# A change to a kernel

A Trainium2 kernel in raw Bass. Each change is traced through the code before it is run; then its result is given, and at the end why.

## The inputs

From the reference program:

~~~python
D_MODEL = 2048
BATCH = 1
SEQ = 256
DEPTH = 1
DEC_BATCH = 8
DEC_SEQ = 4
PAST_LEN = 2048
PAGE_SIZE = 128
HEAD_DIM = 128
NSA_WIDTH = D_MODEL // 2
NSA_HEADS = NSA_WIDTH // HEAD_DIM
NSA_KV_HEADS = 2
HPG = NSA_HEADS // NSA_KV_HEADS
KV_WIDTH = NSA_KV_HEADS * HEAD_DIM
CMP_BLOCK = 32
CMP_STRIDE = 16
SEL_BLOCK = 64
N_SELECT = 16
WINDOW = 512
FORCE_BONUS = 1e4
SEL_QBLOCK = 32
WIN_QBLOCK = 128
RWKV_WIDTH = D_MODEL - NSA_WIDTH
RWKV_HEAD_DIM = 64
RWKV_HEADS = RWKV_WIDTH // RWKV_HEAD_DIM
DECAY_LORA = 64
ICLR_LORA = 64
GATE_LORA = 128
GN_EPS = 64e-5
MIX_WIDTH = NSA_WIDTH + RWKV_WIDTH
N_GROUPS = 4
EXPERTS_PER_GROUP = 8
N_EXPERTS = N_GROUPS * EXPERTS_PER_GROUP
EXPERT_TOP_K = 2
D_EXPERT = 512
MOE_BLOCK = 64
NORM_EPS = 1e-6
NEG_INF = -1e30
Q_OFF = 0
CMP_OFF = Q_OFF + NSA_WIDTH
SLC_OFF = CMP_OFF + 2 * KV_WIDTH
WIN_OFF = SLC_OFF + 2 * KV_WIDTH
RKV_OFF = WIN_OFF + 2 * KV_WIDTH
GATE_OFF = RKV_OFF + 3 * RWKV_WIDTH
IN_WIDTH = GATE_OFF + 3 * NSA_HEADS
~~~

The reference program's inputs, by name, type and shape:

~~~text
x_prompt: float32 [1, 256, 2048]
x_sample: float32 [8, 4, 2048]
c_prompt: float32 [1, 2048]
c_sample: float32 [8, 2048]
cache_cmp_kv: float32 [1, 160, 128, 2, 2, 128]
cache_slc_kv: float32 [1, 160, 128, 2, 2, 128]
page_table: int32 [8, 16]
state_win_kv: float32 [1, 8, 512, 2, 2, 128]
state_wkv: float32 [1, 8, 16, 64, 64]
state_shift: float32 [1, 8, 2048]
w_ada: float32 [1, 2048, 12288]
b_ada: float32 [1, 12288]
norm1: float32 [1, 2048]
w_in: float32 [1, 2048, 5656]
cmp_k_w1: float32 [1, 32, 128, 128]
cmp_k_pe: float32 [1, 32, 128]
cmp_k_w2: float32 [1, 128, 128]
cmp_v_w1: float32 [1, 32, 128, 128]
cmp_v_pe: float32 [1, 32, 128]
cmp_v_w2: float32 [1, 128, 128]
mu_rkv: float32 [1, 3072]
mu_wag: float32 [1, 3, 2048]
decay_w0: float32 [1, 1024]
decay_w1: float32 [1, 2048, 64]
decay_w2: float32 [1, 64, 1024]
iclr_a0: float32 [1, 1024]
iclr_a1: float32 [1, 2048, 64]
iclr_a2: float32 [1, 64, 1024]
gate_g1: float32 [1, 2048, 128]
gate_g2: float32 [1, 128, 1024]
k_k: float32 [1, 1024]
k_a: float32 [1, 1024]
r_k: float32 [1, 16, 64]
ln_x_w: float32 [1, 1024]
ln_x_b: float32 [1, 1024]
w_out: float32 [1, 2048, 2048]
norm2: float32 [1, 2048]
w_router_group: float32 [1, 2048, 4]
b_router_group: float32 [1, 4]
w_router_expert: float32 [1, 2048, 32]
b_router_expert: float32 [1, 32]
w_gate: float32 [1, 32, 2048, 512]
w_up: float32 [1, 32, 2048, 512]
w_down: float32 [1, 32, 512, 2048]
norm_f: float32 [2048]
~~~

## The kernel

This version passes the check below. Parts that the changes do not touch are left out, as marked.

~~~python
from contextlib import ExitStack
import concourse.bass as bass
from concourse import mybir
F32 = mybir.dt.float32
I32 = mybir.dt.int32
ALU = mybir.AluOpType
ACT = mybir.ActivationFunctionType
AX = mybir.AxisListType
P = 128
D = 2048
KT = D // P
TP = 256
# ... lines 13 to 39 left out
class Chain:
# ... lines 41 to 50 left out
    def leave(self, count):
        assert self.n == self.per, self.n
        self.base, self.n = self.start + count * self.per, 0
    def settle(self):
        self.base, self.n = self.base + self.n, 0
def persistent(nc, ctx):
# ... lines 57 to 61 left out
    k.bank = [ctx.enter_context(nc.psum_tensor(f"bank{i}", [P, 512], F32)) for i in range(8)]
    k.steps = Steps(k.sem("dve_step"))
    k.s_norm = [k.sem("norm_" + n) for n in ("squared", "summed", "rooted")]
    k.ident = k.sb("ident", [P, P])
    k.ones = k.sb("ones", [P, P])
# ... lines 67 to 75 left out
def phase_start(k, A):
# ... lines 77 to 82 left out
    with ExitStack() as c:
# ... lines 84 to 124 left out
        with nc.Block() as block:
# ... lines 126 to 219 left out
            def _(pool):
                pool.memset(k.ident[:, :], 0.0).then_inc(s_const, 1)
                pool.memset(k.ones[:, :], 1.0).then_inc(s_const, 1)
# ... lines 223 to 230 left out
                pool.affine_select(out=k.ident[:, :], in_=k.ident[:, :], compare_op=ALU.not_equal, fill=1.0,
# ... lines 232 to 237 left out
            def _(pe):
                pe.wait_ge(s_const, 10)
                pe.wait_ge(s_par, 16 * 13)
                pe.transpose(k.bank[0][:, 0:104], stage[0][0:104, :], k.ident[0:104, 0:104])
                pe.transpose(k.bank[0][:, 104:176], stage[1][0:72, :], k.ident[0:72, 0:72])
                pe.transpose(k.bank[0][:, 176:272], stage[2][0:96, :], k.ident[0:96, 0:96]).then_inc(s_parT, 1)
                pe.wait_ge(s_silu, 1)
                for t in range(KT):
                    ins = pe.transpose(k.bank[1][:, t * NC:(t + 1) * NC], c_act[:, t * P:(t + 1) * P],
                                       k.ident[0:NC, 0:NC])
                ins.then_inc(s_cT, 1)
                pe.wait_ge(s_ready, 3)
                def pe_bias():
# ... lines 251 to 253 left out
                    for i in range(2):
                        ins = pe.transpose(k.bank[6][:, i * CB:(i + 1) * CB], pe_rows[:, i, :], k.ident[0:CB, 0:CB])
# ... lines 256 to 264 left out
                    for i in range(2):
                        ins = pe.matmul(k.bank[6][:, i:i + 1], bias_part[:, i * P:(i + 1) * P], k.ones[:, 0:1], start=True, stop=True)
# ... lines 267 to 282 left out
                def pages(b, lo, hi):
                    for pg in range(lo, hi):
# ... lines 285 to 288 left out
                        for j in range(4):
                            ins = pe.transpose(k.bank[2 + pg % 2][:, j * P:(j + 1) * P],
                                               raw[pg // PG][:, pg % PG, j * P:(j + 1) * P], k.ident[:, :])
# ... lines 292 to 335 left out
            def _(dve):
# ... lines 337 to 343 left out
                dve.tensor_reduce(k.stack[:, :], k.ident[:, :].rearrange("p (j m) -> p m j", j=4), AX.X, ALU.add).then_inc(s_ready, 1)
# ... lines 345 to 402 left out
def phase_norm1(k, A):
    nc = k.nc
    Q = 4
    tmp = k.rkvT[:, 0:KT, 0:NT]
    with ExitStack() as c:
# ... lines 408 to 411 left out
        with nc.Block() as block:
# ... lines 413 to 424 left out
            def _(pe):
                def summed(t):
                    pe.wait_ge(s_q, t + 1)
                    return pe.matmul(k.bank[4][:, 0:NT], k.ones[:, :], tmp[:, t, :], start=(t == 0), stop=(t == KT - 1))
                for i in range(3):
                    pe.wait_ge(k.s_x[i], (16, 16, 32)[i])
                for t in range(KT):
                    if t >= 4:
                        pe.wait_ge(s_c, t - 3)
                    for i in range(3):
                        ins = pe.transpose(k.bank[t % 4][:, i * P:(i + 1) * P], k.x_in[i][:, t * P:(t + 1) * P], k.ident[:, :])
# ... lines 436 to 442 left out
            def _(act):
# ... lines 444 to 450 left out
                for t in range(KT):
                    act.wait_ge(s_n, t // Q + 1)
                    act.activation(k.hT[:, t, 0:TP], tmp[:, t, 0:TP], ACT.Identity, bias=k.mod[:, t, 0:1], scale=g[:, t, 0:1])
            @block.vector
            def _(dve):
# ... lines 456 to 464 left out
                for q in range(KT // Q):
                    tiles = slice(q * Q, (q + 1) * Q)
                    dve.tensor_tensor(tmp[:, tiles, :], k.xT[:, tiles, :], rstd[:, :].unsqueeze(1).to_broadcast([P, Q, NT]),
                                      ALU.mult).then_inc(s_n, 1)
                dve.wait_ge(s_n, KT // Q)
# ... lines 470 to 476 left out
def phase_in(k, A):
# ... lines 478 to 489 left out
    with ExitStack() as c:
        sb = lambda name, shape, dt=F32: k.sb(name, shape, dt, c)
        w, hT, bank = k.w_in, k.hT, k.bank
        wg = sb("w_in_gate", [P, KT, 32])
        low = [sb("low_wa", [P, NT]), sb("low_g", [P, NT])]
# ... lines 495 to 511 left out
        with nc.Block() as block:
# ... lines 513 to 536 left out
            def _(pe):
# ... lines 538 to 549 left out
                def last_turned():
                    pe.wait_ge(s_lc, 2)
                    for t in range(KT):
                        ins = pe.transpose(bank[4 + t // 4][0:NC, (t % 4) * P:(t % 4 + 1) * P], last[:, t, :], k.ident[:, :])
# ... lines 554 to 568 left out
                def high(m):
# ... lines 570 to 575 left out
                    pe.matmul(bank[4 + m % 4][:, 0:NT], w2[i][:, t * P:(t + 1) * P], low[i // 2][rows, :], start=True,
# ... lines 577 to 598 left out
                def branch_gates_turned():
                    pe.wait_ge(s_gc, 1)
                    for i, (at, n) in enumerate(ROWS):
                        ins = pe.matmul(bank[5][0:n, 32 * i:32 * i + 32], low[0][:, at:at + n], k.stack[:, :], start=True, stop=True)
                    ins.then_inc(s_g, 1)
                def states_turned():
# ... lines 605 to 608 left out
                    for pair in range(NB // 2):
                        for t in range(RT):
                            ins = pe.transpose(bank[2 * pair + t // 4][:, (t % 4) * P:(t % 4 + 1) * P],
                                               k.state_rows[pair][:, t * P:(t + 1) * P], k.ident[:, :])
# ... lines 613 to 634 left out
            def _(act):
# ... lines 636 to 638 left out
                def low_activated():
                    act.wait_ge(s_l, 2)
                    act.activation(low[0][0:64, :], bank[4][0:64, 0:NT], ACT.Tanh)
                    act.copy(low[0][64:128, :], bank[4][64:128, 0:NT]).then_inc(s_act, 1)
                    act.activation(low[1][:, :], bank[5][:, 0:NT], ACT.Sigmoid).then_inc(s_act, 1)
# ... lines 644 to 662 left out
                for j in range(N_T):
# ... lines 664 to 681 left out
                    elif j == 42:
                        act.wait_ge(s_g, 1)
                        act.copy(low[0][:, :], bank[4][:, 0:NT]).then_inc(s_gc, 1)
# ... lines 685 to 778 left out
                    if 25 <= j < 33:
                        normed(j - 25)
                    if 31 <= j < 39:
                        bonus(j - 31)
                for pair in range(NB // 2):
                    dve.wait_ge(s_turned, pair + 1)
                    dve.tensor_copy(k.s0[:, 4:8, 2 * pair:2 * pair + 2, :].rearrange("p t b i -> p t (b i)"),
                                    bank[2 * pair + 1][:, :].rearrange("p (t n) -> p t n", t=4)).then_inc(s_s0[1], 1)
HT = 16
CL = 32
N_CHUNK = TP // CL
def scan_buffers(k, c):
    sb = lambda name, shape, dt=F32: k.sb(name, shape, dt, c)
    k.masks = []
    for name in ("prompt", "sample"):
        m = Step()
        m.wide = [sb(f"m_{what}_{name}", [P, 4, CL]) for what in ("up", "low", "incl")]
        m.up, m.low, m.incl = (sb(f"m_{what}_{name}_rows", [P, CL]) for what in ("up", "low", "incl"))
        k.masks.append(m)
    k.rowb4, k.rowb, k.colb = sb("m_row4", [P, 4, NB]), sb("m_row", [P, NB]), sb("m_col", [P, NB, CL])
    k.s_masks, k.s_state_out = k.sem("h_masks"), k.sem("h_states_written")
def scan_masks(k, pool):
    n = [0]
    def select(m, in_, op, base, pattern, cm):
        pool.affine_select(out=m, in_=in_, compare_op=op, fill=0.0, base=base, pattern=pattern,
                           channel_multiplier=cm).then_inc(k.s_masks, 1)
        n[0] += 1
        pool.wait_ge(k.s_masks, n[0])
    for i, m in enumerate(k.masks):
        w = CL if i == 0 else TS
        blk = [P // w, w]
        for tile, op, s in zip(m.wide, (ALU.is_gt, ALU.is_gt, ALU.is_ge), (1, -1, 1)):
            t = tile[:, :, :].rearrange("p a t -> p (a t)")
            select(t, k.ones[:, :], op, 0, [[s, P]], -s)
            tb = t.rearrange("p (a t) -> p a t", t=w)
            if s == 1:
                select(tb, tb, ALU.is_ge, 0, [[-w, blk[0]], [0, w]], 1)
            else:
                select(tb, tb, ALU.is_ge, w - 1, [[w, blk[0]], [0, w]], -1)
    r4 = k.rowb4[:, :, :].rearrange("p a b -> p (a b)")
    select(r4, k.ones[:, 0:32], ALU.is_ge, 0, [[-TS, 32]], 1)
    select(r4, r4, ALU.is_ge, TS - 1, [[TS, 32]], -1)
    select(k.colb[:, :, :], k.ones[:, 0:CL].unsqueeze(1).to_broadcast([P, NB, CL]), ALU.is_ge, 0, [[-TS, NB], [1, CL]], 0)
    select(k.colb[:, :, :], k.colb[:, :, :], ALU.is_ge, TS - 1, [[TS, NB], [-1, CL]], 0)
def phase_scan(k, A):
    nc = k.nc
    with ExitStack() as c:
        sb = lambda name, shape, dt=F32: k.sb(name, shape, dt, c)
        Q = HT // 4
        LEV = 5
        d0, d1, pc = sb("decay_in", [P, RT, CL]), sb("decay_first", [P, RT, CL]), sb("decay_prod", [P, RT, CL])
        pinv, pprev = sb("decay_inv", [P, RT, CL]), sb("decay_prev", [P, RT, CL])
        bh, kh, vc = sb("bhat", [P, RT, CL]), sb("khat", [P, RT, CL]), sb("v_chunk", [P, RT, CL])
        pw = [sb(f"pow{i}", [P, 3, Q, CL]) for i in range(2)]
        sets = []
        for i in range(2):
            u = Step()
            u.ar = sb(f"ahat_rhat{i}", [P, 2, RT, CL])
            u.mk, u.pt = sb(f"MK{i}", [P, Q, CL]), sb(f"invT{i}", [P, Q, CL])
            u.rbk, u.rows = sb(f"RBK{i}", [P, Q, 2, CL]), sb(f"bkv_rows{i}", [P, 3, Q, 64])
            u.pend = sb(f"decay_end{i}", [P, RT])
            sets.append(u)
        x, sa = sb("X", [P, Q, 64]), sb("SA", [P, Q, 64])
        states, s0 = [sb(f"state{i}", [P, RT, 64]) for i in range(2)], k.s0
        ahm = k.a[:, :, :].rearrange("p a n -> p (a n)")[:, 0:RT * NB * CL].rearrange("p (t b c) -> p t b c", t=RT, b=NB)
        flat = lambda tile: k.rkvT[:, tile:tile + 7, :].rearrange("p a n -> p (a n)")[:, 0:Q * NB * 64]\
            .rearrange("p (q b i) -> p q b i", q=Q, b=NB)
        sam, vm = flat(0), flat(RT)
        x_rows = k.x_rows
        s_rd, s_pr, s_mk, s_rw = (k.scan_sem("h_" + n) for n in ("hats_ready", "products", "masked", "rows_copied"))
        s_lp, s_lv = k.scan_sem("h_level_pe"), k.scan_sem("h_level_dve")
        s_xp, s_xv, s_sp, s_sv = (k.scan_sem("h_" + n) for n in ("x_pe", "x_copied", "sa_pe", "sa_copied"))
        s_tp, s_tv, s_yp, s_ya = (k.scan_sem("h_" + n) for n in ("state_pe", "state_added", "y_pe", "y_copied"))
        s_ta = k.scan_sem("h_change_added")
        s_am = k.scan_sem("h_ahat_by_sample")
        s_fold, s_dp, s_dv = k.scan_sem("h_by_sample"), k.scan_sem("h_delta_pe"), k.scan_sem("h_delta_added")
        s_op, s_oa = k.scan_sem("h_out_turned"), k.scan_sem("h_out_copied")
        bank = k.bank
        u_of = lambda n: sets[n % 2]
        cols_of = lambda n: slice(n * CL, (n + 1) * CL) if n < N_CHUNK else slice(TP, NT)
        def head(h):
            pb, rb = 64 * (h % 2), 64 * (h % 2) + 32 * (h // 2 % 2)
            return h // 2, slice(pb, pb + 64), h // 4, slice(rb, rb + 32)
        LOW, YB = 256, (4, 7)
        levels = bank[3][:, 0:3 * P].rearrange("p (a q t) -> p a q t", a=3, q=Q)
        with nc.Block() as block:
            @block.tensor
            def _(pe):
                def products(n):
                    u = u_of(n)
                    pe.wait_ge(s_rd, n + 1)
                    if n:
                        pe.wait_ge(s_rw, n)
                        pe.wait_ge(s_lv, LEV * n)
                    g = bank[0][:, :].rearrange("p (q m a t) -> p q m a t", q=Q, m=2, a=2)
                    for h in range(HT):
                        t, pb, q, rb = head(h)
                        pe.matmul(bank[1][rb, q * 64:(q + 1) * 64], vc[:, t, :], k.ident[:, pb], start=True, stop=True)
                    for h in range(HT):
                        t, pb, q, rb = head(h)
                        pe.matmul(g[rb, q, 0, :, :], bh[pb, t, :], u.ar[pb, :, t, :], start=True, stop=True)
                        pe.matmul(g[rb, q, 1, :, :], kh[pb, t, :], u.ar[pb, :, t, :], start=True, stop=True)
                        pe.matmul(bank[5][rb, LOW + q * CL:LOW + (q + 1) * CL], u.ar[pb, 0, t, :], bh[pb, t, :], start=True, stop=True)
                    for i, src in enumerate((bh, kh)):
                        for h in range(HT):
                            t, pb, q, rb = head(h)
# ... lines 885 to 892 stand in the diff
                        pe.wait_ge(s_lv, LEV * n + i)
                    if i < 4:
                        for h in range(HT):
                            _, _, q, rb = head(h)
                            ins = pe.matmul(bank[3][rb, q * CL:(q + 1) * CL], cur[rb, 1, q, :], cur[rb, 0, q, :], start=True, stop=True)
                    lo, hi = (1 if i < 3 else 2), (3 if i > 0 else 2)
                    for h in range(HT):
                        _, _, q, rb = head(h)
                        ins = pe.matmul(levels[rb, lo:hi, q, :], cur[rb, 0, q, :], cur[rb, lo:hi, q, :], start=True, stop=True)
                    ins.then_inc(s_lp, 1)
                def x_product(n):
                    u = u_of(n)
                    pe.wait_ge(s_rw, n + 1)
                    pe.wait_ge(s_mk, n + 1)
                    if n < N_CHUNK:
                        pe.wait_ge(s_tv, n + 1)
                    else:
                        pe.wait_ge(s_am, 1)
                    st = states[n % 2]
                    for h in range(HT):
                        _, _, q, rb = head(h)
                        pe.matmul(bank[6][rb, q * 64:(q + 1) * 64], u.mk[rb, q, :], u.rows[rb, 2, q, :], start=(h < 4), stop=False,
                                  skip_group_check=True)
                    for b in range(1 if n < N_CHUNK else NB):
                        for h in range(HT):
                            t, pb, q, rb = head(h)
                            a, s = (u.ar[pb, 0, t, :], st[pb, t, :]) if n < N_CHUNK else (ahm[pb, t, b, :], s0[pb, t, b, :])
                            ins = pe.matmul(bank[6][rb, q * 64:(q + 1) * 64], a, s, start=False, stop=True, skip_group_check=True)
                    ins.then_inc(s_xp, 1)
                def sa_product(n):
                    pe.wait_ge(s_lv, LEV * (n + 1))
                    pe.wait_ge(s_xv, n + 1)
                    for h in range(HT):
                        _, _, q, rb = head(h)
                        ins = pe.matmul(bank[6][rb, 256 + q * 64:256 + (q + 1) * 64], u_of(n).pt[rb, q, :], x[rb, q, :], start=True,
                                        stop=True)
                    ins.then_inc(s_sp, 1)
                def state_product(n):
                    u = u_of(n)
                    if n:
                        pe.wait_ge(s_ya, n)
                    for t in range(RT):
                        out = lambda pb: bank[YB[t % 2]][pb, P + t // 2 * 64:P + (t // 2 + 1) * 64]
                        for h in (2 * t, 2 * t + 1):
                            _, pb, q, rb = head(h)
                            pe.matmul(out(pb), u.rows[rb, 0, q, :], sa[rb, q, :], start=True, stop=False)
                        for h in (2 * t, 2 * t + 1):
                            _, pb, q, rb = head(h)
                            ins = pe.matmul(out(pb), u.rows[rb, 1, q, :], u.rows[rb, 2, q, :], start=False, stop=True)
                    ins.then_inc(s_tp, 1)
                def y_product(n):
                    u = u_of(n)
                    if n < N_CHUNK:
                        pe.wait_ge(s_ta, n + 1)
                    else:
                        pe.wait_ge(s_ya, n)
                    st = states[n % 2]
                    out = lambda t, pb, i, w: bank[YB[t % 2]][pb, t // 2 * CL + i:t // 2 * CL + i + w]
                    for i, src in enumerate((sa, u.rows[:, 2, :, :])):
                        for h in range(HT):
                            t, pb, q, rb = head(h)
                            pe.matmul(out(t, pb, 0, CL), src[rb, q, :], u.rbk[rb, q, i, :], start=(i == 0 and h < 4),
                                      stop=False, skip_group_check=True)
                    for b in range(1 if n < N_CHUNK else NB):
                        for h in range(HT):
                            t, pb, q, rb = head(h)
                            w = CL if n < N_CHUNK else TS
                            s = st[pb, t, :] if n < N_CHUNK else s0[pb, t, b, :]
                            ins = pe.matmul(out(t, pb, b * w, w), s, u.ar[pb, 1, t, b * w:(b + 1) * w],
                                            start=False, stop=True, skip_group_check=True)
                    ins.then_inc(s_yp, 1)
                products(0)
                for i in range(LEV):
                    level(0, i)
                for n in range(N_CHUNK + 1):
                    front = n < N_CHUNK
                    x_product(n)
                    if front:
                        products(n + 1)
                    sa_product(n)
# ... lines 973 to 982 left out
                u = u_of(N_CHUNK)
                pe.wait_ge(s_fold, 2)
                for t in range(RT):
                    if t >= 4:
                        pe.wait_ge(s_dv, t - 3)
                    for i, src in enumerate((sam, vm)):
                        for h in (2 * t, 2 * t + 1):
                            _, pb, q, rb = head(h)
                            ins = pe.matmul(bank[t % 4][pb, :], u.rows[rb, i, q, :], src[rb, q, :, :].rearrange("p b i -> p (b i)"),
                                            start=(i == 0), stop=(i == 1))
                    ins.then_inc(s_dp, 1)
                pe.wait_ge(s_ya, N_CHUNK + 1)
                for t in range(RT):
                    ins = pe.transpose(bank[4 + t // 4][0:64, (t % 4) * P:(t % 4 + 1) * P], states[0][:, t, :], k.ident[:, :])
                ins.then_inc(s_op, 1)
                pe.wait_ge(s_dv, RT)
                for pair in range(NB // 2):
                    at = (0, 2, 6, 0)[pair]
                    if pair == 3:
                        pe.wait_ge(s_oa, 4)
                    for t in range(RT):
                        ins = pe.transpose(bank[at + t // 4][:, (t % 4) * P:(t % 4 + 1) * P],
                                           s0[:, t, 2 * pair:2 * pair + 2, :].rearrange("p b i -> p (b i)"), k.ident[:, :])
                    ins.then_inc(s_op, 1)
            @block.scalar
            def _(act):
                def rows(n):
                    act.wait_ge(s_pr, n + 1)
                    fr = u_of(n).rows[:, :, :, :].rearrange("p m q i -> p (m q i)")
                    act.copy(fr[:, 512:768], bank[1][:, 0:256])
                    act.copy(fr[:, 0:512], bank[2][:, :]).then_inc(s_rw, 1)
                def y(n):
                    act.wait_ge(s_yp, n + 1)
                    for i in range(2):
                        ins = act.copy(k.y[:, i:RT:2, cols_of(n)], bank[YB[i]][:, 0:P].rearrange("p (t c) -> p t c", c=CL))
                    ins.then_inc(s_ya, 1)
                rows(0)
                for n in range(N_CHUNK + 1):
                    if n < N_CHUNK:
                        rows(n + 1)
                    y(n)
                act.wait_ge(s_op, 1)
                for i in range(2):
                    act.copy(x_rows[0:64, i * 512:(i + 1) * 512], bank[4 + i][0:64, :]).then_inc(s_oa, 1)
                for pair in range(NB // 2):
                    at = (0, 2, 6, 0)[pair]
                    act.wait_ge(s_op, 2 + pair)
                    for i in range(2):
                        act.copy(k.state_rows[pair][:, i * 512:(i + 1) * 512], bank[at + i][:, :]).then_inc(s_oa, 1)
            @block.vector
            def _(dve):
                step = k.steps.chain(dve)
                fl = lambda v: v[:, :, :].rearrange("p k t -> p (k t)")
                seg_of = lambda n: slice(0, CL, CL if n < N_CHUNK else TS)
                def decays(n):
                    cols, seg = cols_of(n), seg_of(n)
                    step(dve.tensor_scalar(d0[:, :, :], k.dec[:, :, cols], 1.0, None, ALU.mult))
                    dve.tensor_scalar(d1[:, :, seg], k.dec[:, :, cols][:, :, seg], 1.0, None, ALU.mult)
                    step(dve.memset(d0[:, :, seg], 0.0))
                    step(dve.tensor_tensor_scan(fl(pc), fl(d0), fl(d1), 0.0, ALU.mult, ALU.add))
                def inverse_decays(n):
                    step(dve.tensor_copy(fl(pprev)[:, 1:RT * CL], fl(pc)[:, 0:RT * CL - 1]))
                    dve.memset(pprev[:, :, seg_of(n)], 1.0)
                    step(dve.reciprocal(pinv[:, :, :], pc[:, :, :]))
                def hats(n):
                    cols = cols_of(n)
                    K, V = (k.rkvT[:, i * RT:(i + 1) * RT, cols] for i in (1, 2))
                    dve.tensor_copy(u_of(n).pend[:, :], pc[:, :, CL - 1:CL].rearrange("p k o -> p (k o)"))
                    dve.tensor_tensor(bh[:, :, :], k.a[:, :, cols], pinv[:, :, :], ALU.mult)
                    dve.tensor_tensor(kh[:, :, :], K, pinv[:, :, :], ALU.mult)
                    dve.tensor_scalar(vc[:, :, :], V, 1.0, None, ALU.mult)
                def ahat_rhat(n):
                    u, cols = u_of(n), cols_of(n)
                    if n >= 2:
                        dve.wait_ge(s_yp, n - 1)
                    dve.scalar_tensor_tensor(out=u.ar[:, 0, :, :], in0=k.kk[:, :, cols], scalar=-1.0, in1=pprev[:, :, :],
                                             op0=ALU.mult, op1=ALU.mult)
                    dve.tensor_tensor(u.ar[:, 1, :, :], k.rkvT[:, 0:RT, cols], pc[:, :, :], ALU.mult).then_inc(s_rd, 1)
                def masked(n):
                    u, m = u_of(n), k.masks[n == N_CHUNK]
                    dve.wait_ge(s_pr, n + 1)
                    g = bank[0][:, :].rearrange("p (q m a t) -> p q m a t", q=Q, m=2, a=2)
                    over_q = lambda v: v[:, :].unsqueeze(1).to_broadcast([P, Q, CL])
                    dve.tensor_tensor(pw[0][:, 0, :, :], bank[5][:, LOW:LOW + P].rearrange("p (q t) -> p q t", q=Q), over_q(m.low), ALU.mult)
                    step(dve.tensor_tensor(pw[0][:, 1, :, :], g[:, :, 0, 0, :], over_q(m.up), ALU.mult))
                    dve.tensor_tensor(u.mk[:, :, :], g[:, :, 1, 0, :], over_q(m.up), ALU.mult)
                    for i in range(2):
                        dve.tensor_tensor(u.rbk[:, :, i, :], g[:, :, i, 1, :], over_q(m.incl), ALU.mult)
                    dve.tensor_tensor(pw[1][:, 2, :, :], pw[0][:, 1, :, :], over_q(k.stack), ALU.add).then_inc(s_mk, 1)
                    dve.wait_ge(s_mk, n + 1)
                def level(n, i):
                    u, cur, nxt = u_of(n), pw[i % 2], pw[(i + 1) % 2]
                    dve.wait_ge(s_lp, LEV * n + i + 1)
                    fl3 = lambda v: v.rearrange("p q t -> p (q t)")
                    if i > 0:
                        sum_ = u.pt[:, :, :] if i == 4 else nxt[:, 2, :, :]
                        ins = dve.tensor_tensor(fl3(sum_), fl3(cur[:, 2, :, :]), bank[3][:, 2 * P:3 * P], ALU.add)
                    if i < 4:
                        w = 2 if i < 3 else 1
                        ins = dve.tensor_copy(nxt[:, 0:w, :, :].rearrange("p a q t -> p (a q t)"), bank[3][:, 0:w * P])
                    ins.then_inc(s_lv, 1)
                    dve.wait_ge(s_lv, LEV * n + i + 1)
                full = lambda v: v[:, :, :].rearrange("p q i -> p (q i)")
                dve.wait_ge(k.s_masks, 16)
                for m in k.masks:
                    for wide, narrow in zip(m.wide, (m.up, m.low, m.incl)):
                        dve.tensor_reduce(narrow[:, :], wide[:, :, :].rearrange("p a t -> p t a"), AX.X, ALU.add)
                dve.tensor_reduce(k.rowb[:, :], k.rowb4[:, :, :].rearrange("p a b -> p b a"), AX.X, ALU.add)
                dve.memset(k.router_bias[:, :], 0.0).then_inc(k.s_no_bias, 1)
                dve.memset(d1[:, :, :], 0.0)
                dve.memset(states[0][:, :, :], 0.0).then_inc(s_tv, 1)
                decays(0)
                inverse_decays(0)
                hats(0)
                ahat_rhat(0)
                masked(0)
                level(0, 0)
                decays(1)
                level(0, 1)
                inverse_decays(1)
                level(0, 2)
                hats(1)
                level(0, 3)
                ahat_rhat(1)
                level(0, 4)
                for n in range(N_CHUNK + 1):
                    front, prep = n < N_CHUNK, n + 2 <= N_CHUNK
                    dve.wait_ge(s_xp, n + 1)
                    dve.tensor_copy(full(x), bank[6][:, 0:256]).then_inc(s_xv, 1)
                    if front:
                        masked(n + 1)
                    dve.wait_ge(s_sp, n + 1)
                    dve.tensor_copy(full(sa), bank[6][:, 256:512]).then_inc(s_sv, 1)
                    if not front:
                        break
                    level(n + 1, 0)
                    if prep:
                        decays(n + 2)
                    elif n == N_CHUNK - 1:
                        dve.wait_ge(s_rd, N_CHUNK + 1)
                        for t in range(RT):
                            ins = dve.tensor_tensor(ahm[:, t, :, :], u_of(N_CHUNK).ar[:, 0, t, :].unsqueeze(1).to_broadcast([P, NB, CL]),
                                                    k.colb[:, :, :], ALU.mult)
                        ins.then_inc(s_am, 1)
                    dve.wait_ge(s_tp, n + 1)
                    new = states[(n + 1) % 2]
                    for i in range(2):
                        ins = dve.tensor_tensor(new[:, i:RT:2, :], states[n % 2][:, i:RT:2, :],
                                                bank[YB[i]][:, P:P + 256].rearrange("p (t i) -> p t i", i=64), ALU.add)
                    ins.then_inc(s_ta, 1)
                    dve.wait_ge(s_ta, n + 1)
                    dve.tensor_tensor(new[:, :, :], new[:, :, :], u_of(n).pend[:, :].unsqueeze(2).to_broadcast([P, RT, 64]),
                                      ALU.mult).then_inc(s_tv, 1)
                    level(n + 1, 1)
                    if prep:
                        inverse_decays(n + 2)
                    level(n + 1, 2)
                    if prep:
                        hats(n + 2)
                    level(n + 1, 3)
                    if prep:
                        ahat_rhat(n + 2)
                    level(n + 1, 4)
                dve.wait_ge(s_sv, N_CHUNK + 1)
                for i, (src, dst) in enumerate(((sa, sam), (u_of(N_CHUNK).rows[:, 2, :, :], vm))):
                    for q in range(Q):
                        ins = dve.tensor_tensor(dst[:, q, :, :], src[:, q, :].unsqueeze(1).to_broadcast([P, NB, 64]),
# ... lines 1150 to 1152 left out
                for t in range(RT):
# ... lines 1154 to 1156 left out
                    dve.tensor_tensor(s0[:, t, :, :], s0[:, t, :, :], pc[:, t, TS - 1:CL:TS].unsqueeze(2)
# ... lines 1158 to 1172 left out
def phase_groupnorm(k, A):
    nc = k.nc
    with ExitStack() as c:
# ... lines 1176 to 1181 left out
        with nc.Block() as block:
# ... lines 1183 to 1194 left out
            def _(pool):
                how = dict(compare_op=ALU.is_ge, fill=0.0)
                pool.affine_select(out=gather, in_=k.ones[:, :].rearrange("p (t h) -> p t h", t=RT), base=0,
# ... lines 1198 to 1201 left out
                pool.affine_select(out=spread, in_=k.ones[0:HT, :].unsqueeze(1).to_broadcast([HT, RT, P]), base=0,
# ... lines 1203 to 1215 left out
                pool.affine_select(out=k.over[:, :], in_=k.ones[0:NCS, 0:NSEL], compare_op=ALU.is_ge, fill=0.0,
# ... lines 1217 to 1248 left out
            def _(dve):
# ... lines 1250 to 1252 left out
                dve.scalar_tensor_tensor(out=centre, in0=k.headones[:, :], scalar=-1.0 / 64, in1=k.ident[:, :],
# ... lines 1254 to 1283 left out
def phase_rows(k, A, c):
# ... lines 1285 to 1289 left out
    with ExitStack() as own:
        w1, w2, NC2 = k.c_w1, k.c_w2, NT // CS + NCP
        part, both = k.sb("cp_part", [P, 2, P], F32, own), k.sb("cp_both", [P, NC2], F32, own)
# ... lines 1293 to 1296 left out
        with nc.Block() as block:
            @block.gpsimd
            def _(pool):
# ... lines 1300 to 1306 left out
                pool.affine_select(out=k.rowok[:, :], in_=k.ones[:, 0:1], compare_op=ALU.is_ge, fill=0.0, base=-(CB - 1),
# ... lines 1308 to 1311 left out
            def _(pe):
                def turned(m):
# ... lines 1314 to 1317 left out
                    for j in range(4):
                        ins = pe.transpose(k.bank[m % 6][0:n, j * P:(j + 1) * P],
                                           k.pT[:, CMP_T + 4 * q + j, at:at + n], k.ident[:, :])
# ... lines 1321 to 1358 left out
            def _(dve):
                step = k.steps.chain(dve)
                step(dve.memset(part[:, :, :], 0.0))
                step(dve.tensor_tensor(both[:, :], k.ident[:, 0:NC2], k.ident[:, 64:64 + NC2], ALU.add))
# ... lines 1363 to 1407 left out
def phase_attend_prompt(k, A):
    nc = k.nc
    with ExitStack() as c:
# ... lines 1411 to 1419 left out
        with nc.Block() as block:
# ... lines 1421 to 1429 left out
            def _(pool):
# ... lines 1431 to 1433 left out
                pool.affine_select(out=earlier_table(k),
                                   in_=k.ones[:, 0:1].unsqueeze(2).to_broadcast([P, NSEL, NSEL]),
# ... lines 1436 to 1438 left out
            def _(pe):
# ... lines 1440 to 1449 left out
                def turned(h):
                    for t in range(2):
                        pe.wait_ge(s_n, 2 * h + t + 1)
                        v = s_[h % 2][t]
                        pe.transpose(k.bank[7][0:NCP, t * P:(t + 1) * P], v[:, 0:NCP], k.ident[:, :])
                        for j in range(2 * NK[t] // P):
                            ins = pe.transpose(k.bank[4 + t][:, j * P:(j + 1) * P], v[:, 16 + j * P:16 + (j + 1) * P],
                                               k.ident[:, :])
# ... lines 1458 to 1644 left out
def phase_attend_samples(k, A):
    nc = k.nc
    with ExitStack() as c:
# ... lines 1648 to 1659 left out
        before = earlier_table(k)
# ... lines 1661 to 1681 left out
        with nc.Block() as block:
# ... lines 1683 to 1702 left out
            def _(pe):
                def turn_keys(n):
# ... lines 1705 to 1709 left out
                    for u in range(4):
                        m = 4 * n + u
                        for g in range(GROUPS):
# ... lines 1713 to 1716 left out
                            for i in range(4):
                                ins = pe.transpose(k.bank[x % K_BANKS][:, i * P:(i + 1) * P],
                                                   raw(n, u)[:, i, g * P:(g + 1) * P], k.ident[:, :])
# ... lines 1720 to 1728 left out
                def turn_probs(n):
                    pe.wait_ge(s_ex, n + 1)
                    for i in range(4):
                        ins = pe.transpose(turned[:, i * P:(i + 1) * P], s_[n % 2][:, i, :], k.ident[:, :])
# ... lines 1733 to 1755 left out
                def pre_turn(s):
                    pe.wait_ge(s_dve, 4 * s + NORMED)
                    pe.transpose(pre2[0:NCS, 0:P], s_c[:, :], k.ident[:, :])
                    for br in range(2):
                        ins = pe.transpose(pre2[0:NS, (1 + br) * P:(2 + br) * P], s_n[:, br, :], k.ident[:, :])
# ... lines 1761 to 1775 left out
                def final(s):
# ... lines 1777 to 1779 left out
                    for g in range(GROUPS):
                        ins = pe.transpose(pre2[:, g * P:(g + 1) * P], orow[:, g * P:(g + 1) * P], k.ident[:, :])
# ... lines 1782 to 1990 left out
def phase_out(k, A):
    nc = k.nc
    with ExitStack() as c:
# ... lines 1994 to 1998 left out
        with nc.Block() as block:
# ... lines 2000 to 2004 left out
            def _(pe):
# ... lines 2006 to 2016 left out
                pe.matmul(k.bank[4][:, 0:NT], k.ones[:, :], total[:, :], start=True, stop=False)
                pe.wait_ge(s_sq, KT)
                pe.matmul(k.bank[4][:, 0:NT], k.ones[:, :], sq[:, (KT - 1) % 2, :], start=False, stop=True)
# ... lines 2020 to 2059 left out
def phase_route(k, A):
    nc = k.nc
    with ExitStack() as c:
# ... lines 2063 to 2065 left out
        tri = sb("earlier", [P, P])
# ... lines 2067 to 2080 left out
        part, both = rstd, sb("both_halves", [P, NL])
        s_sd, s_gn, s_g, s_pr, s_sa, s_lp, s_pc, s_bo = (k.sem("r_" + n) for n in (
            "rooted", "group_normed", "gains_made", "prompt_scaled", "samples_scaled", "logit_parts", "parts_copied", "halves_made"))
        with nc.Block() as block:
# ... lines 2085 to 2088 left out
            def _(pool):
# ... lines 2090 to 2102 left out
                pool.affine_select(out=tri[:, :], in_=k.ones[:, :], compare_op=ALU.is_gt, fill=0.0, base=0,
                                   pattern=[[1, P]], channel_multiplier=-1).then_inc(s_i, 1)
            @block.tensor
            def _(pe):
# ... lines 2107 to 2116 left out
                for i, (at, r) in enumerate(ROWS):
                    pe.matmul(k.bank[1][0:r, 64 * i:64 * i + NL], k.ones[:, 0:r], bias[:, :], start=True, stop=False)
                    ins = pe.matmul(k.bank[1][0:r, 64 * i:64 * i + NL], part[:, at:at + r], both[:, :], start=False, stop=True)
                ins.then_inc(s_l, 1)
                def rows_turned(n):
# ... lines 2122 to 2125 left out
                    for j in range(4):
                        ins = pe.transpose(k.bank[4 + n % 4][0:r, j * P:(j + 1) * P], k.h2T[:, 4 * q + j, at:at + r],
                                           k.ident[:, :])
# ... lines 2129 to 2132 left out
                for i, (_, r) in enumerate(ROWS):
                    out = k.bank[3][0:r, i * NEXP:(i + 1) * NEXP]
                    for j in range(i):
                        pe.matmul(out, k.ones[:, 0:r], M[:, j, :], start=(j == 0), stop=False)
                    pe.matmul(out, tri[0:r, 0:r], M[0:r, i, :], start=(i == 0), stop=True)
                for i, (_, r) in enumerate(ROWS):
                    ins = pe.matmul(k.bank[2][:, 0:NEXP], k.ones[0:r, :], M[0:r, i, :], start=(i == 0),
# ... lines 2140 to 2172 left out
            def _(dve):
# ... lines 2174 to 2188 left out
                dve.tensor_tensor(both[:, :], k.ident[:, 0:NL], k.ident[:, 64:64 + NL], ALU.add).then_inc(s_bo, 1)
# ... lines 2190 to 2240 left out
                step(dve.tensor_copy(k.count[:, :], k.bank[2][:, 0:NEXP]))
def extra_blocks(k, dve, c):
# ... lines 2243 to 2251 left out
    cnt = k.count[:, :]
# ... lines 2253 to 2300 left out
def phase_moe(k, A):
    nc = k.nc
    with ExitStack() as c:
# ... lines 2304 to 2336 left out
        bank = k.bank
        XB = (7, 3)
        YB = ((5, 6), (3, 4))
# ... lines 2340 to 2360 left out
        with nc.Block() as block:
# ... lines 2362 to 2388 left out
            def _(pe):
# ... lines 2390 to 2408 left out
                def pick(m, fresh):
# ... lines 2410 to 2414 left out
                    for q in range(4):
# ... lines 2416 to 2419 left out
                        for j in range(4):
                            t = 4 * q + j
                            ins = pe.transpose(bank[XB[q % 2]][:, j * P:(j + 1) * P], rows[:, t * P:(t + 1) * P], k.ident[:, :])
# ... lines 2423 to 2441 left out
                def turn_hidden(n, b):
                    for cc in range(2):
                        ins = pe.transpose(bank[2][:, (2 * b + cc) * P:(2 * b + cc + 1) * P], h[:, b, cc * P:(cc + 1) * P],
                                           k.ident[:, :])
                    ins.then_inc(s_ht, 1)
                def down(n, b):
                    pe.wait_ge(s_htc, 2 * n + b + 1)
                    for f in range(4):
# ... lines 2450 to 2452 left out
                        for j in range(2):
                            for dh in range(2):
                                at = dh * (D // 2) + j * 512
                                ins = pe.matmul(bank[YB[b][j]][64 * dh:64 * dh + 64, :],
# ... lines 2457 to 2461 left out
                def turn(r, n, fresh, before, ahead):
# ... lines 2463 to 2473 left out
                    for b in range(2):
                        for i, (at, r) in enumerate(ROWS):
                            ins = pe.transpose(bank[WB[b]][:, at:at + r], give[0:r, i, b, :, :].rearrange("p a s -> p (a s)"),
                                               k.ident[0:r, 0:r])
# ... lines 2478 to 2497 left out
                def turned(r, hi, c):
# ... lines 2499 to 2505 left out
                    for t in range(4):
                        ins = pe.transpose(chunk_bank(c)[0:n, t * P:(t + 1) * P], k.acc[:, 4 * q + t, at:at + n], k.ident[:, :])
                    ins.then_inc(s_tt, 1)
                def last(r, hi):
                    def squares_summed(lo, to):
                        pe.wait_ge(s_sq, KT * r + to)
                        for i in range(lo, to):
                            j = 32 * (i % 4)
                            ins = pe.matmul(bank[7][j:j + 32, 0:NT], k.ones[:, 0:32], sq[:, i % 6, :], start=(i < 4), stop=(i >= KT - 4))
# ... lines 2515 to 2521 left out
                    for j, (at, n) in enumerate(ROWS):
                        ins = pe.matmul(bank[7][0:n, 300 + j:301 + j], total[:, at:at + n], k.ones[:, 0:1], start=True, stop=True)
# ... lines 2524 to 2545 left out
            def _(act):
# ... lines 2547 to 2551 left out
                def turn(r, n, fresh, before, ahead):
                    for b in range(2):
# ... lines 2554 to 2567 left out
                        for j in range(2):
                            act.copy(y[:, b, j * 512:(j + 1) * 512], bank[YB[b][j]][:, :]).then_inc(s_yc, 1)
# ... lines 2570 to 2685 left out
def step_kernel(nc, A):
    with ExitStack() as ctx:
# ... lines 2688 to 2748 left out
        k.count, k.onum, k.ef = k.sb("expert_tokens", [P, NEXP]), k.sb("extra_number", [P, N_OVER]), k.sb("expert_float", [P, N_BLK + 1])
# ... lines 2750 to 2798 left out
~~~

## The check

Each version is built for the chip and then run in the instruction-level simulator with its race detector on. The run must end, and the outputs must be finite and agree with the reference within bounds. A version can fail by a data race, a semaphore race, a deadlock, NaN or inf, wrong values, a read of memory that it has not written, or a refusal by the build. The simulator fills memory that was never written with NaN and refuses most reads of bytes that still belong to an earlier tile.

## Change 1, to the kernel above

~~~diff
--- before.py
+++ after.py
@@ -885,8 +885,12 @@
                             ins = pe.matmul(bank[2][rb, i * 256 + q * 64:i * 256 + (q + 1) * 64], src[pb, t, :], k.ident[pb, pb],
                                             start=True, stop=True)
                     ins.then_inc(s_pr, 1)
+                def keep_clock(count):
+                    for _ in range(count):
+                        pe.matmul(bank[5][:, 0:P], k.ident[:, :], k.ones[:, :], start=True, stop=True)
                 def level(n, i):
                     u, cur = u_of(n), pw[i % 2]
+                    keep_clock((2, 0, 0, 2, 1)[i])
                     if i == 0:
                         pe.wait_ge(s_mk, n + 1)
                     else:
~~~

### Trace

1. The single hunk does two things. It defines `keep_clock(count)`, which issues `pe.matmul(bank[5][:, 0:P], k.ident[:, :], k.ones[:, :], start=True, stop=True)` `count` times. It also calls it as the first engine work of `level(n, i)` with counts 2, 0, 0, 2, 1 for i = 0 to 4. It touches PSUM bank 5, columns 0 to 127, on all 128 partitions, and reads `k.ident` and `k.ones`. No semaphore is added. The call stands above the wait on `s_mk` (i = 0) or on `s_lv` (i > 0).

2. Operands. `k.ident` and `k.ones` are both `[P, P]`, `F32` by the default of `sb` as used here. The contraction is over 128 partitions, the output is 128 x 128 fp32, that is 512 bytes per partition, inside one 2 KiB bank. TensorE reads SBUF and writes PSUM. Both tiles are filled by gpsimd in `phase_start`, and the passing scan already reads `k.ident` on PE in `products` and `k.ones` on gpsimd in `scan_masks`. The scan's printed lines write neither tile, so the operands are sound.

3. Bytes in bank 5. `products` writes `bank[5][rb, LOW + q * CL:...]` with `LOW = 256`, Q = 4, CL = 32: columns 256 to 383. `masked` reads `bank[5][:, LOW:LOW + P]`, the same columns. The new output is columns 0 to 127, so no bytes overlap. Could `start=True` damage the low product? The Trainium skill (PSUM page) states that such a matmul clears the written bits over the bank and quadrants, not data. The low products are each single groups with `start=True, stop=True`, all issued before `keep_clock`, and PE writes land in issue order. Their values therefore survive, and wrong sums are excluded here.

4. Does disjointness of columns suffice? The PSUM page of the Trainium skill says that TensorE writing and VectorE reading one bank in the same 32-partition quadrant at once is a collision even at disjoint columns. The matmul writes all four quadrants, and `masked` reads all four. What matters is therefore an order between them.

5. First trip, n = 0. PE order: `products(0)`, its last matmul carrying `ins.then_inc(s_pr, 1)`, then `level(0, 0)`: `keep_clock(2)`, and only then `pe.wait_ge(s_mk, n + 1)` with value 1. DVE order: `ahat_rhat(0)`, `masked(0)` with `dve.wait_ge(s_pr, n + 1)` satisfied at 1, whose first instruction is the read of `bank[5][:, LOW:LOW + P]` into `pw[0]`. The two new matmuls follow the increment on PE with no wait; the read follows the same increment on DVE. `s_mk` reaches 1 only at the last instruction of `masked(0)`, and PE waits for it after the new writes. Nothing makes either side precede the other. DVE is released exactly when PE moves to the two matmuls, so overlap is also likely in time.

6. Could another semaphore close it? The matmuls increment nothing, so DVE cannot wait for them. PE's last waits before them are `s_rd >= 1` in `products(0)`, which precede `s_pr` and say nothing about the read. The suspicion stands at the very first level.

7. Calls with i = 3 and i = 4 for n = 0. Before `level(0, 3)`, PE has waited `s_mk >= 1` in `level(0, 0)`, and `s_mk` sits on the last instruction of `masked(0)`. The bank 5 read precedes it, and DVE is in order; at `level(0, 2)` PE has also waited `s_lv >= 2`, incremented after `masked(0)` waited on its own `s_mk`. The next bank 5 read is `masked(1)`, which needs `s_pr >= 2` from later PE work. These calls are ordered.

8. Middle and last trips. `masked(n + 1)` on DVE comes after `s_xv`, and `products(n + 1)` releases it. PE then runs `sa_product(n)`, waiting `s_lv >= 5(n + 1)` and `s_xv >= n + 1`, both reached before `masked(n + 1)`. The calls of `level(n + 1, 0)` stand in left-out lines 973 to 982, so those trips are not decided here; the n = 0 case does not need them.

9. Liveness. No added wait exists, and no increment is moved, so `s_lp` and `s_pr` counts remain 5 per chunk and 1 per chunk. No deadlock or semaphore race arises. The final phase writes bank 5 in the transposes after `s_ya`, on PE itself, after every level.

10. Weighing. One fault remains: the unordered TensorE write and VectorE read of bank 5 at `level(0, 0)` against `masked(0)`. It is absent from byte overlap but present as a bank conflict. The passing code makes waits for the same kind of pair: `state_product` waits `s_ya` though `y` reads only columns 0 to 127. The forecast is a race report on bank 5, with the residual doubt that the detector judges by bytes.

Verdict before the run: it fails with a data race (chance of passing: 8 in 100).

### Result

The version failed with a data race.

~~~text
PsumBankConflict: PSUM bank conflict (core 0): DVE READ(bank5) and the earlier PE WRITE(bank5) both use PSUM bank 5, partitions 0-31, and nothing orders them: the earlier instruction is PE instruction #2636 and engine DVE is only synchronized with PE instructions through #2634.
Prior Instruction I-4133 :  PE Matmult out=[dt.float32@bank5_set:[[512, 128], [1, 128]]] in=[dt.float32@sb_ones_set:[[128, 128], [1, 128]], dt.float32@sb_ident_set:[[128, 128], [1, 128]]] start_tensor_calc=True stop_tensor_calc=True tile_size=(128, 128) tile_position=(0, 0) 
Current Instruction I-7907 : DVE TensorTensor wait:S[h_products]>=1 out=[dt.float32@sb_pow0_set:[[384, 128], [1, 128]]] in=[dt.float32@bank5_set+256:[[512, 128], [1, 128]], dt.float32@sb_m_low_prompt_rows_set:[[32, 128], [0, 4], [1, 32]]] op=AluOpType.mult 
~~~

## Trying a fix

Steps 5 and 10 found it: PE instruction #2636, `keep_clock` writing bank 5 at i = 0, against the `TensorTensor` of `masked(0)`, ordered only through #2634 by `h_products`. The i = 0 call needs a bank without pending reads: bank 3, freed by `s_lv` waits in `products`.

~~~diff
--- before.py
+++ after.py
@@ -886,10 +886,10 @@
                                             start=True, stop=True)
                     ins.then_inc(s_pr, 1)
-                def keep_clock(count):
+                def keep_clock(count, out):
                     for _ in range(count):
-                        pe.matmul(bank[5][:, 0:P], k.ident[:, :], k.ones[:, :], start=True, stop=True)
+                        pe.matmul(out, k.ident[:, :], k.ones[:, :], start=True, stop=True)
                 def level(n, i):
                     u, cur = u_of(n), pw[i % 2]
-                    keep_clock((2, 0, 0, 2, 1)[i])
+                    keep_clock((2, 0, 0, 2, 1)[i], bank[3][:, 3 * P:4 * P] if i == 0 else bank[5][:, 0:P])
                     if i == 0:
                         pe.wait_ge(s_mk, n + 1)
~~~

At i = 0 the earlier DVE reads of bank 3 lie behind `s_lv >= LEV * n`, or behind `s_rd >= 1` at n = 0, and the next waits for `s_lp`. Columns 384 to 511 hold no level data. At i = 3 and 4 bank 5 is free, since `level(n, 0)` waited on `s_mk`. No count changes. The risk left is a use of bank 3 in lines 973 to 982 or an earlier phase's reader. Chance of passing: 92 in 100.

The patched version passed the check.

The pass confirms that the i = 0 fillers can stand above the `s_mk` wait in bank 3 and that those at i = 3 and 4 are ordered in bank 5; the patched version was not run on a chip. It cures the fault and gives up no filler. Below the `s_mk` wait bank 5 would serve as well, since its reads are then done, but the fillers would no longer cover that wait.

## Why change 1 failed

The rule is per bank and 32-partition quadrant, by the PSUM page of the Trainium skill, so columns 0 to 127 against 256 to 383 do not separate the two. Before the change, the next printed PE write to bank 5 stood in `products(n + 1)`, behind the `s_mk` wait of `level(n, 0)`. A chip is exposed too: an overlap raises `PSUM_COLLISION` and mostly gives the reader wrong data.

The trace in hindsight. Steps 4 and 5 decided it and hold: the bank rule, and two matmuls after the `s_pr` increment and above the `s_mk` wait. The inference in step 6 that DVE cannot wait for the matmuls because they increment nothing is false: the later `s_lp` increment of the same level on PE covers them, and the patch relies on it. `masked(0)` simply has no such wait before its read.

The result settles the doubt in step 10 that the detector might judge by bytes: it reports banks. Step 8 left the later `level(n + 1, 0)` calls open, and the failing run names only the first trip. The patched version passed with its i = 0 fillers in bank 3 and with those at i = 3 and 4 still in bank 5, which agrees with step 7.

To carry over. When filler matmuls are added to a PSUM bank, check every VectorE or ScalarE access to that bank in the 32-partition quadrants that the filler writes, whatever the columns. A matmul placed after the increment that releases such a reader and before the wait for it to finish is unordered with the read, unless another wait orders the two.
